# A change to a kernel

A Trainium2 kernel in raw Bass. Each change is traced through the code before it is run; then its result is given, and at the end why.

## The inputs

From the reference program:

~~~python
D_MODEL = 1024
BATCH = 1
SEQ = 1024
DEPTH = 2
N_EVEN = (DEPTH + 1) // 2
N_ODD = DEPTH // 2
DN_ALPHA = (2.0 * DEPTH) ** 0.25
DN_BETA = (8.0 * DEPTH) ** -0.25
RNN_WIDTH = D_MODEL // 2
RNN_HEADS = 8
RNN_HEAD_DIM = RNN_WIDTH // RNN_HEADS
CONV_WIDTH = 4
RG_C = 8.0
MLA_HEADS = 8
MLA_NOPE = 64
MLA_ROPE = 32
MLA_V = 64
MLA_Q_RANK = D_MODEL // 4
MLA_KV_RANK = D_MODEL // 8
MLA_WIDTH = MLA_HEADS * MLA_V
ROPE_THETA = 10000.0
Q_BLOCK = 128
AB_WIDTH = RNN_WIDTH + MLA_WIDTH
AB_IN = RNN_WIDTH + AB_WIDTH + MLA_Q_RANK + MLA_KV_RANK + MLA_ROPE
SSD_INNER = 2 * D_MODEL
SSD_HEAD_DIM = 64
SSD_HEADS = SSD_INNER // SSD_HEAD_DIM
SSD_GROUPS = 4
SSD_STATE = 128
SSD_CHUNK = 128
SSD_CONV_DIM = SSD_INNER + 2 * SSD_GROUPS * SSD_STATE
SSD_IN = SSD_INNER + SSD_CONV_DIM + SSD_HEADS
DEPTH_2 = 1
HEAD_DIM = 64
W_CONV = D_MODEL // 2
W_ATTN = D_MODEL - W_CONV
N_CONV_GROUPS = W_CONV // HEAD_DIM
N_ATTN_HEADS = W_ATTN // HEAD_DIM
CONV_K = 3
D_FF = 4 * D_MODEL
def setup_inputs(seed=0):
    out = dict(first_inputs(seed))
    for name, value in second_inputs(seed + 1).items():
        if name != "x":
            out[name + "_2"] = value
    return out
def setup_inputs(seed=0):
    import zlib
    import numpy as np
    out = dict(_drawn_inputs(seed))
    spreads = {}
    factors = {'ab_gate_a_b': 8.0,
     'ab_gate_x_b': 8.0,
     'mla_q_norm': 8.0,
     'mla_kv_norm': 8.0,
     'ssd_conv_b': 3.063,
     'g_ple_2': 39.678,
     'ab_conv_b': 2.729}
    for name, (base, spread) in spreads.items():
        noise = np.random.default_rng([zlib.crc32(name.encode()), seed]).standard_normal(out[name].shape)
        drawn = base * np.exp(spread * noise) if base else spread * noise
        out[name] = __import__('jax').numpy.asarray(drawn.astype(out[name].dtype))
    for name, factor in factors.items():
        out[name] = (out[name] * factor).astype(out[name].dtype)
    return out
~~~

## The kernel

This version passes the check below. Parts that the changes do not touch are left out, as marked.

~~~python
import concourse.bass as bass
from concourse import mybir
from contextlib import ExitStack
import numpy as np
F32 = mybir.dt.float32
F32R = mybir.dt.float32r
BF16 = mybir.dt.bfloat16
I32 = mybir.dt.int32
ALU = mybir.AluOpType
ACT = mybir.ActivationFunctionType
AX = mybir.AxisListType
P = 128
TOK = 1024
HB = 512
D = 1024
KT = D // P
# ... lines 17 to 22 left out
GROUPS, HPG, PDIM = 4, 8, 64
CHUNKS = TOK // P
SSD_HEADS = GROUPS * HPG
SB_SCALE = 64.0 ** -0.5
# ... lines 27 to 30 left out
N_SSD = 34
SSD_SLABS = 14
N_CORE = N_SSD + 7
N_IN2 = N_SSD + GROUPS * SSD_SLABS
# ... lines 35 to 46 left out
NVEC = _at
C_ID, C_AFTER, C_UPTO, C_ONES, C_BLK, C_NEGQ, C_NEGK, C_NOTLATER, C_NEGS = range(9)
# ... lines 49 to 55 stand in the diff
class Tally:
    def __init__(self, eng, sem, base=0):
        self.eng, self.sem, self.n, self.start = eng, sem, base, 0
    def __call__(self, ins):
        ins.then_inc(self.sem, 1)
        self.n = self.n + 1
    def wait(self):
        self.eng.wait_ge(self.sem, self.n)
    def loop(self, i, per):
        self.start, self.per = self.n, per
        self.n = i * per + self.start
    def end(self, times):
        self.n = self.start + self.per * times
def program(nc, x_t, pos, w, vec, rows, consts, p_t, out):
    ctx = ExitStack()
    with ctx:
        base = [(nc.sbuf_base + 127) // 128 * 128]
        def place(at, name, shape, dt):
            n = int(np.prod(shape[1:])) * (2 if dt == BF16 else 4)
            t = nc.alloc_sbuf_tensor_at(name, shape, dt, offset=at)
            return t, at + (n + 127) // 128 * 128
# ... lines 77 to 79 left out
        def sem(name):
            return ctx.enter_context(nc.semaphore(name))
        def region(specs):
            at, got = base[0], []
            for name, shape, dt in specs:
                t, at = place(at, name, shape, dt)
                got.append(t)
            assert at <= nc.sbuf_usable_end, (at, nc.sbuf_usable_end)
            return got, at
# ... lines 89 to 94 stand in the diff
        VC = sb("VC", [P, NVEC])
# ... lines 96 to 108 stand in the diff
            return pair(p).rearrange("p b t -> p (b t)")
        def col(name, j=0, n=1):
            return VC[:, VEC[name] + j:VEC[name] + j + n]
        (XCH, XCL, R, I_, A_, T_), _ = region([
# ... lines 113 to 115 left out
        (CQH, CQL, CKH, CKL, TRIG, K_, V_, MX, Q_), at = region([
            ("cq_hi", [P, 2, TOK], F32R), ("cq_lo", [P, 2, TOK], F32R), ("ckv_hi", [P, TOK], F32R),
            ("ckv_lo", [P, TOK], F32R), ("trig", [P, TOK], F32), ("mla_k", [P, 2, TOK], F32),
            ("mla_v", [P, 2, KT, P], F32), ("mla_mx", [P, 2, 8], F32), ("mla_q", [P, 2, TOK], F32)])
# ... lines 120 to 126 left out
        AN, _ = place(at, "angle", [P, 2, TOK], F32)
        (XR, TN, SQN, MU, RS), _ = region([
            ("x_again", [P, 2, TOK], F32), ("norm_t", [P, 2, TOK], F32), ("norm_sq", [P, 2, TOK], F32),
            ("norm_mu", [P, TOK], F32), ("norm_rs", [P, TOK], F32)])
        at = base[0]
        XS, at = place(at, "ssd_x", [P, 4, TOK], F32)
        YH, _ = place(base[0], "ssd_y_hi", [P, 4, TOK], F32R)
        YL, _ = place(at, "ssd_y_lo", [P, 4, TOK], F32R)
        Z, at = place(at, "ssd_z", [P, 4, TOK], F32)
        BT, at = place(at, "ssd_b", [P, TOK], F32)
        CT, at = place(at, "ssd_c", [P, TOK], F32)
        DTS, at = place(at, "ssd_dt", [P, 6, CHUNKS * SSD_HEADS], F32)
        AVH, _ = place(at, "ssd_a_upto_hi", [P, HPG, P], F32R)
        AV, at = place(at, "ssd_a_upto", [P, HPG, P], F32)
        E, at = place(at, "ssd_decay", [P, 2, HPG, P], F32)
        CV, _ = place(at, "ssd_conv", [P, 2, TOK], F32)
        XF, at = place(at, "ssd_xdt", [P, 2, HB], F32)
        XFD, at = place(at, "ssd_xdt_decayed", [P, 2, HB], F32)
        BK, at = place(at, "ssd_b_rows", [P, 2, P], F32)
        CB, at = place(at, "ssd_cb", [P, P], F32)
        ST, at = place(at, "ssd_state", [P, HB], F32)
        YR, at = place(at, "ssd_y_rows", [P, 2, HB], F32)
        AVL, at = place(at, "ssd_a_upto_lo", [P, HPG, P], F32R)
        AH, at = place(at, "ssd_a_hi", [P, CHUNKS * SSD_HEADS], F32R)
        AL, at = place(at, "ssd_a_lo", [P, CHUNKS * SSD_HEADS], F32R)
        assert at <= nc.sbuf_usable_end, at
# ... lines 153 to 168 stand in the diff
        PL, at = place(at, "ple_p_lo", [P, 2, TOK], F32R)
        assert at <= nc.sbuf_usable_end, at
# ... lines 171 to 176 left out
        s_w_hi = sem("w_hi_made")
        s_w_ready = sem("w_ready")
# ... lines 179 to 185 stand in the diff
        s_xhi = sem("x_hi_made")
        s_xlo = sem("x_split")
# ... lines 188 to 224 left out
        class Part:
            def __init__(self, sem, base):
                self.sem, self.base = sem, base
            def wait(self, eng, n):
                eng.wait_ge(self.sem, self.base + n)
        def norm_sems(center=False, bias=False, split=True, streamed=False):
# ... lines 231 to 235 left out
        ln2 = norm_sems(True, True, False)
        mix = norm_sems()
        mlp = norm_sems(streamed=True)
# ... lines 239 to 254 stand in the diff
        s_hv = sem("head_variance_steps")
        s_hr = sem("head_roots")
# ... lines 257 to 263 left out
        s_fe = sem("ffn_down_even_added")
# ... lines 265 to 323 left out
            def wait(self, eng, k):
                n = self.n0 + k
                eng.wait_ge(s_evac[n % 2], n // 2 + 1)
        class Down:
            def wait(self, eng, k):
                n = N_PLE - 4 + k // 2
                if k % 2 == 0:
                    eng.wait_ge(s_fe, 4 * FFN_BLOCKS - 4 + k // 2 + 2)
                else:
                    eng.wait_ge(s_evac[n % 2], n // 2 + 1)
        @block.tensor
        def _(pe):
            def product(outs, n, hi, lo, tiles=range(8), first=0, whole=None, ready=None):
                whole = whole or tiles
                slot = n % 2
                for k in tiles:
                    if ready is not None:
                        pe.wait_ge(ready[0], ready[1] + (k - first + 1))
                    for wt, acts in ((w_hi, (hi, lo)), (w_lo, (hi,))):
                        for a in acts:
                            for half in range(2):
                                mm = nc.tensor.matmul(
                                    outs[:, half, :], wt[:, slot, k, :], a[:, k - first, half * HB:(half + 1) * HB],
                                    start=(k == whole[0] and wt is w_hi and a is hi),
                                    stop=(k == whole[-1] and wt is w_lo))
                return mm
# ... lines 350 to 497 left out
            product(pair(N_DT % 2), N_DT, XH, XL, ready=(ln1["lo"].sem, ln1["lo"].base)).then_inc(s_slab, 1)
# ... lines 499 to 576 left out
            def out_slabs(n0, g):
                for q in range(4):
                    n = n0 + q
                    pe.wait_ge(s_w_ready, SSD_SLABS * g + (n + 1))
                    for e in range(2):
# ... lines 582 to 586 left out
                        mm = product(pair(2 + e), n, YH, YL, range(4 * e, 4 * e + 4), 4 * e,
                                     ready=(s_gl, 4 * g) if q == 0 and e == 0 else None)
# ... lines 589 to 614 left out
            def stream(n0, count, hi, lo, ready=None):
                for n in (n0, n0 + 1):
                    take(n)
                    product(pair(n % 2), n, hi, lo, ready=ready if n == n0 else None).then_inc(s_slab, 1)
                with pe.Fori(1, count // 2) as i:
                    for e in range(2):
                        n = n0 + e
# ... lines 622 to 687 stand in the diff
                    pe.wait_ge(s_hv, k - 1)
                for half in range(2):
                    mm = nc.tensor.matmul(PS[:, 4 + 2 * (k % 2) + half, :], CN[:, C_BLK, :], HQ[:, k % 2, half * HB:(half + 1) * HB],
# ... lines 691 to 694 left out
            def up(n0, dyn):
                for q in range(4):
                    n = n0 + q
                    pe.wait_ge(s_w_ready, 2 * dyn + (n + 1) if dyn is not None else n + 1)
                    pe.wait_ge(s_evac[n % 2], dyn + n // 2 if dyn is not None else n // 2)
                    product(pair(n % 2), n, XH, XL,
                            ready=(mlp["lo"].sem, mlp["lo"].base) if dyn is None and q == 0 else None).then_inc(s_slab, 1)
            def down(b, n0, turn, done):
                for q in range(4):
                    n = n0 + q
                    dyn = 0 if turn is None else 8 * turn
# ... lines 706 to 740 left out
            stream(N_PLE + 2, 8, XH, XL, (ple["lo"].sem, ple["lo"].base))
            norm_pe_streamed(fin)
        @block.scalar
        def _(act):
# ... lines 745 to 824 left out
            def exponentials(i, u, following):
                units = [(hf, j) for hf in range(2) for j in range(4 * (hf + 1))]
                for k, (hf, j) in enumerate(units):
                    q0 = max(0, j * P - hf * HB)
# ... lines 829 to 858 left out
            def norm_squares(s, k, streamed=True):
                if k >= 2:
                    s["ss"].wait(act, max(k - 2, 1) if streamed else k - 1)
                nc.scalar.activation(SQN[:, k % 2, :], H[:, k, :], ACT.Square).then_inc(s["sq"].sem, 1)
            def norm_root(s, eps, streamed=True):
# ... lines 864 to 867 left out
                    s["ss"].wait(act, KT)
                inverse_root(RS[:, :], flat(3), D, eps, s["v"].sem, s["v"].base, s["rs"].sem)
# ... lines 870 to 876 stand in the diff
                    else:
                        ready.wait(act, k + 1)
                    norm_squares(s, k, False)
                norm_root(s, EPS5 if bias else EPS6, False)
                for k in range(KT):
                    if not bias:
                        norm_hi(s, k)
# ... lines 884 to 889 stand in the diff
            norm_act(ln1, "ln1_b")
            act.wait_ge(s_slab, N_DT + 1)
            nc.scalar.activation(DTR[0:SSD_HEADS, :], flat(N_DT % 2)[0:SSD_HEADS, :], ACT.Copy).then_inc(s_evac[N_DT % 2], 1)
            act.wait_ge(s_dt, 1)
            e_, ab_ = AV[:, 0:2, :].rearrange("p a b -> p (a b)"), AV[:, 2:4, :].rearrange("p a b -> p (a b)")
            nc.scalar.activation(ab_, DTS[:, 0, :], ACT.Abs).then_inc(s_dta, 1)
            act.wait_ge(s_dta, 1)
            nc.scalar.activation(e_, ab_, ACT.Exp, scale=-1.0).then_inc(s_dta, 1)
            nc.scalar.activation(RW[:, 64:96], RW[:, 32:64], ACT.Exp).then_inc(s_dta, 1)
            nc.scalar.activation(AFTER_R[:, :], CN[:, C_AFTER, :], ACT.Copy).then_inc(s_dta, 1)
# ... lines 900 to 904 left out
            def silu_conv(n, q, g):
                act.wait_ge(s_evac[n % 2], (SSD_SLABS // 2) * g + n // 2 + 1)
                dst = BT[:, :] if q == 0 else CT[:, :] if q == 1 else XS[:, q - 2, :]
# ... lines 908 to 936 left out
            def after(g):
# ... lines 938 to 942 left out
                for m in range(4):
                    act.wait_ge(s_gt, 4 * g + (m + 1))
                    nc.scalar.activation(YH[:, m, :], CV[:, m % 2, :], ACT.Copy).then_inc(s_gh, 1)
# ... lines 946 to 953 left out
                silu_z(N_CORE + 13, 0, 0, g)
# ... lines 955 to 999 stand in the diff
                    if k >= 2:
                        act.wait_ge(s_hs, k - 1)
                    nc.scalar.activation(HQ[:, k % 2, :], src, ACT.Square).then_inc(s_hq, 1)
# ... lines 1003 to 1022 left out
            def up(b, n0, turn):
                dyn, cnt = (0, 4 * b) if turn is None else (16 * turn, 8 * turn + 4 * b)
# ... lines 1025 to 1076 left out
        def _(dve):
# ... lines 1078 to 1261 left out
                    v.tensor_tensor(XL[:, k, :], src, XH_f[:, k, :], ALU.subtract).then_inc(s["lo"].sem, 1)
# ... lines 1263 to 1366 left out
            def conv_tile(n, q, g, cg):
# ... lines 1368 to 1374 left out
                for d in (1, 2, 3):
                    ins = v.scalar_tensor_tensor(out=y[:, d:TOK], in0=src[:, 0:TOK - d], scalar=wcol(3 - d),
# ... lines 1377 to 1382 left out
            def out_tiles(n0, g, centre=None):
                for q in range(4):
# ... lines 1385 to 1389 left out
                    if centre:
                        done = (SSD_SLABS // 2) * g + n // 2 + 1
# ... lines 1392 to 1414 left out
            for tally in (a_t, b_t, c_t, cv):
                tally.end(GROUPS - 1)
            group(GROUPS - 1)
            centre2 = Tally(dve, ln2["c"].sem, ln2["c"].base)
            out_tiles(N_CORE + 3, GROUPS - 1, centre2)
# ... lines 1420 to 1489 stand in the diff
                    if k >= 2:
                        dve.wait_ge(s_hl, k - 1)
                    src = CONV[:, k, :] if k < 4 else ATT[:, k - 4, :]
                    v.scalar_tensor_tensor(out=HT[:, k % 2, :], in0=src, scalar=col("g_co", k), in1=HR[:, k % 2, :],
                                           op0=ALU.mult, op1=ALU.mult).then_inc(s_ht, 1)
                if k:
                    dve.wait_ge(s_hh, k)
                    v.tensor_tensor(XL[:, k - 1, :], HT[:, (k - 1) % 2, :], XH_f[:, k - 1, :], ALU.subtract).then_inc(s_hl, 1)
# ... lines 1498 to 1504 stand in the diff
            norm_dve(mlp, "g_mlp")
            def up_tile(b, q, n, half, cnt):
                dve.wait_ge(s_evac[n % 2], half + n // 2 + 1)
                v.tensor_tensor(FT[:, q % 2, :], FT[:, q % 2, :], FT[:, q % 2, :], ALU.mult).then_inc(s_ff, 1)
                dve.wait_ge(s_fh, cnt + q + 1)
                v.tensor_tensor(UL[:, b % 2, q, :], FT[:, q % 2, :], UH[:, b % 2, q, :].bitcast(F32), ALU.subtract).then_inc(s_fl, 1)
            def down_tiles(n, dyn, done, q):
                dve.wait_ge(s_fo, 4 * done + (q + 1))
                v.tensor_tensor(H[:, 2 * q, :], H[:, 2 * q, :], flat(2), ALU.add).then_inc(s_fe, 1)
                dve.wait_ge(s_slab, 2 * dyn + (n + 1))
                v.tensor_tensor(H[:, 2 * q + 1, :], H[:, 2 * q + 1, :], flat(3), ALU.add).then_inc(s_evac[n % 2], 1)
# ... lines 1516 to 1550 left out
def _layout(inputs):
# ... lines 1552 to 1554 left out
    def slabs(wm, kt):
        K, M = wm.shape
        per = 8 // kt
        a = wm.reshape(K // P // kt, kt, P, M // P // per, per, P)
        return a.transpose(0, 3, 2, 4, 1, 5).reshape(-1, P, 1024)
# ... lines 1560 to 1598 left out
    for g in range(GROUPS):
        out.append(part["z", g])
        if g < GROUPS - 1:
            out += [part["b", g + 1], part["c", g + 1], part["out", g], part["x", g + 1], part["z0", g + 1]]
# ... lines 1603 to 1614 stand in the diff
        if b < FFN_BLOCKS:
            out.append(slabs(up[:, 512 * b:512 * b + 512], 8))
        if b:
            out.append(slabs(down[512 * (b - 1):512 * b], 4))
# ... lines 1619 to 1675 left out
~~~

## The check

Each version is built for the chip and then run in the instruction-level simulator with its race detector on. The run must end, and the outputs must be finite and agree with the reference within bounds. A version can fail by a data race, a semaphore race, a deadlock, NaN or inf, wrong values, a read of memory that it has not written, or a refusal by the build. The simulator fills memory that was never written with NaN and refuses most reads of bytes that still belong to an earlier tile.

## Change 1, to the kernel above

~~~diff
--- before.py
+++ after.py
@@ -49,7 +49,24 @@
 NCONST = 9
 SB_UNITS = [(hf, j) for hf in range(2) for j in range(4 * hf + 3, -1, -1)]
 NU = len(SB_UNITS)
-N_SB = N_IN2 + 12
+SB_ORDER = [("v", 0), ("q", 0), ("k", 0), ("cc", 0), ("cu", 0), ("v", 1), ("q", 1), ("k", 1),
+            ("cb", 0), ("cc", 1), ("v", 2), ("q", 2), ("k", 2), ("cu", 1), ("cb", 1), ("cc", 2),
+            ("v", 3), ("q", 3), ("k", 3), ("cu", 2), ("cb", 2), ("cc", 3), ("cu", 3), ("cb", 3)]
+SB_AT = {key: N_IN2 + _i for _i, key in enumerate(SB_ORDER)}
+SB_BANK_USE = [key for key in SB_ORDER if key[0] != "k"]
+SB_FILL = [
+    [(2, 1), (2, 0), (3, 0), (2, 0), (2, 0), (2, 0), (2, 1), (2, 1), (2, 1), (1, 2), (2, 1), (3, 0), (2, 2), (2, 2)],
+    [(2, 1), (2, 0), (3, 0), (2, 0), (2, 0), (2, 0), (2, 1), (2, 1), (2, 1), (1, 2), (2, 1), (3, 0), (2, 2), (2, 2)],
+    [(2, 1), (2, 1), (2, 1), (3, 0), (2, 1), (1, 2), (2, 1), (3, 1), (3, 1), (3, 1), (3, 1), (3, 0), (2, 2), (2, 2)],
+    [(2, 1), (2, 1), (2, 1), (3, 0), (2, 0), (2, 1), (3, 0), (2, 1), (1, 2), (3, 1), (2, 1), (3, 0), (2, 1), (1, 0)]]
+SB_STEPS = NU + 2
+SB_WIDE = [max(0, j * P - hf * HB) for hf, j in SB_UNITS]
+def sb_finished(m, step, place):
+    done = 24 + sum(a + b for mm in range(m) for a, b in SB_FILL[mm]) + sum(a + b for a, b in SB_FILL[m][:step])
+    done += SB_FILL[m][step][0] if place else 0
+    return [SB_ORDER[n] for n in range(done // 8, (done + SB_FILL[m][step][place]) // 8)]
+def sb_bank_turn(key):
+    return SB_BANK_USE.index(key)
 DT_STEPS = 23
 TWO_PI_PARTS = (6.28125, 0.0019350051879882812, 3.019916050561733e-07)
 MAX_STEPS = {5: (0, 1), 6: (2, 3), 7: (4,), 8: (5,), 9: (6,), 10: (7,)}
@@ -89,6 +106,7 @@
         w_stage = sb("w_stage", [P, 2, 8, P])
         w_hi = sb("w_hi", [P, 2, 8, P], F32R)
         w_lo = sb("w_lo", [P, 2, 8, P], F32R)
+        h_at = base[0]
         H = sb("H", [P, KT, TOK])
         XH = sb("XH", [P, KT, TOK], F32R)
         XL = sb("XL", [P, KT, TOK], F32R)
@@ -96,13 +114,16 @@
         CN = sb("CN", [P, NCONST, P])
         RW = sb("RW", [P, 96])
         ident_b = sb("ident_b", [P, P], BF16)
+        negq_at = base[0]
         negq_b = sb("negq_b", [P, P], BF16)
         negk_b = sb("negk_b", [P, P], BF16)
         SM = sb("SM", [P, 10, 8])
+        after_at = base[0]
         AFTER_R = sb("after_r", [P, P], F32R)
         EPS5, EPS6 = SM[:, 0, 6:7], SM[:, 0, 7:8]
         XH_f, XL_f = XH[:, :, :].bitcast(F32), XL[:, :, :].bitcast(F32)
         PS = ctx.enter_context(nc.psum_tensor("PS", [P, 8, HB], F32))
+        h_kept = nc.dram_tensor("h_kept", (KT, P, TOK), F32, kind="Internal").ap()
         def pair(p):
             return PS[:, 2 * p:2 * p + 2, :]
         def flat(p):
@@ -153,16 +174,32 @@
         SUM2 = YR[:, :, :].rearrange("p a b -> p (a b)")
         DTR = E[:, 1, :, :].rearrange("p h l -> p (h l)")
         DT, ADT, DS, ECS, DEC = (DTS[:, q, :].rearrange("p (c h) -> p c h", h=SSD_HEADS) for q in range(5))
-        (CONV, ATT, QH, KH, VT, VH, SB_L, SB_P, SB_A), at = region([
-            ("conv_out", [P, 4, TOK], F32), ("attn_out", [P, 4, TOK], F32), ("sb_q", [P, TOK], F32), ("sb_k", [P, TOK], F32),
-            ("sb_v_t", [P, TOK], F32), ("sb_v", [P, KT, P], F32), ("sb_log", [P, 2, 2, HB], F32),
-            ("sb_softplus", [P, 3, 2, HB], F32), ("sb_a", [P, 3, 2, HB], F32)])
-        at = base[0] + 48 * 1024
+        CONV, at = place(h_at, "conv_out", [P, 4, TOK], F32)
+        ATT, at = place(at, "attn_out", [P, 4, TOK], F32)
+        assert at == h_at + KT * TOK * 4
+        ZS, at = place(base[0], "sb_z", [P, 3, 2, HB], F32)
+        WL, _ = place(base[0], "sb_weight_lo", [P, 3, 2, HB], F32R)
+        SPL, _ = place(at, "sb_softplus_lo", [P, 3, 2, HB], F32R)
+        SPF, at = place(at, "sb_softplus", [P, 3, 2, HB], F32)
+        SPH, at = place(at, "sb_softplus_hi", [P, 3, 2, HB], F32R)
+        WH, at = place(at, "sb_weight_hi", [P, 2, 2, HB], F32R)
+        QHI, at = place(at, "sb_q_hi", [P, TOK], F32R)
+        QLO, at = place(at, "sb_q_lo", [P, TOK], F32R)
+        KHI, at = place(at, "sb_k_hi", [P, TOK], F32R)
+        KLO, at = place(at, "sb_k_lo", [P, TOK], F32R)
+        VHL, at = place(at, "sb_v_hi_lo", [P, KT, 2, P], F32R)
+        VT, at = place(at, "sb_v_t", [P, TOK], F32)
+        CC, at = place(at, "conv_gated", [P, TOK], F32)
+        OS, at = place(at, "sb_out_low_part", [P, HB], F32)
+        REST_R, at = place(at, "rest_r", [P, P], F32R)
+        assert at <= nc.sbuf_usable_end, at
+        H2, _ = place(base[0] + 32 * 1024, "h_again", [P, KT, TOK], F32)
+        FROM_R, _ = place(after_at, "from_r", [P, P], F32R)
+        negs_b, _ = place(negq_at, "negs_b", [P, P], BF16)
+        at = base[0]
         HQ, at = place(at, "head_sq", [P, 2, TOK], F32)
         HR, at = place(at, "head_rs", [P, 2, TOK], F32)
         HT, at = place(at, "head_t", [P, 2, TOK], F32)
-        CC = SB_P[:, 0, :, :].rearrange("p a b -> p (a b)")
-        CU = SB_P[:, 1, :, :].rearrange("p a b -> p (a b)")
         (FT, UH, UL), _ = region([("ffn_t", [P, 2, TOK], F32), ("ffn_u_hi", [P, 2, 4, TOK], F32R), ("ffn_u_lo", [P, 2, 4, TOK], F32R)])
         PJ, at = place(base[0] + 32 * 1024, "ple_proj", [P, KT, TOK], F32)
         PH, at = place(at, "ple_p_hi", [P, 2, TOK], F32R)
@@ -179,7 +216,6 @@
         s_slab = sem("slab_done")
         s_evac = [sem("evac_even"), sem("evac_odd")]
         s_st_out = [sem("out_stored_even"), sem("out_stored_odd")]
-        s_dg = sem("sb_diagonal_steps")
         block = ctx.enter_context(nc.Block())
         s_x = [sem(f"x_loaded{j}") for j in range(4)]
         s_setup = sem("setup_dve")
@@ -239,16 +275,29 @@
         ple = norm_sems(streamed=True)
         fin = norm_sems(split=False, streamed=True)
         s_cc = sem("conv2_steps")
+        s_hk = sem("h_kept")
+        s_h2 = sem("h_again_loaded")
+        s_mask = sem("sb_masks_made")
+        s_bank = sem("sb_slab_bank_freed")
         s_vt = sem("sb_v_turned")
-        s_vc = sem("sb_v_copied")
+        s_vh = sem("sb_v_hi_made")
+        s_vl = sem("sb_v_split")
+        s_qh = sem("sb_q_hi_made")
+        s_kh = sem("sb_k_hi_made")
+        s_kl = sem("sb_k_split")
         s_z = sem("sb_scores")
+        s_zc = sem("sb_scores_copied")
         s_al = sem("sb_log_steps")
         s_sp = sem("sb_softplus_made")
-        s_ls = sem("sb_log_sigmoid_made")
+        s_sph = sem("sb_softplus_hi_made")
+        s_spl = sem("sb_softplus_split")
         s_su = sem("sb_suffix_sums")
         s_d = sem("sb_log_weights")
         s_w = sem("sb_weights")
+        s_wh = sem("sb_weights_hi_made")
+        s_wl = sem("sb_weights_split")
         s_o = sem("sb_value_products")
+        s_os = sem("sb_output_low_parts")
         s_at = sem("sb_output_copied")
         s_hq = sem("head_squares")
         s_hs = sem("head_square_sums")
@@ -622,66 +671,100 @@
                         pe.wait_ge(s_w_ready, 2 * i + (n + 1))
                         pe.wait_ge(s_evac[n % 2], i + n // 2)
                         product(pair(n % 2), n, hi, lo).then_inc(s_slab, 1)
-            stream(N_IN2, 12, XH, XL, (mix["lo"].sem, mix["lo"].base))
-            with pe.Fori(0, 2) as i:
-                for mm_ in range(2):
-                    def at(per, k):
-                        return (2 * per) * i + (per * mm_ + k)
-                    for q in range(3):
-                        n = N_SB + 3 * mm_ + q
-                        pe.wait_ge(s_w_ready, 6 * i + (n + 1))
-                        pe.wait_ge(s_evac[n % 2], 3 * i + n // 2)
-                        pe.wait_ge(s_at, at(4, 1))
-                        product(pair(n % 2), n, XH, XL).then_inc(s_slab, 1)
-                    for q in range(3):
-                        n = N_SB + 3 * mm_ + q
-                        pe.wait_ge(s_evac[n % 2], 3 * i + n // 2 + 1)
-                    for t in range(KT):
-                        mm = nc.tensor.transpose(PS[:, 6 + t // 4, (t % 4) * P:(t % 4 + 1) * P], VT[:, t * P:(t + 1) * P], CN[:, C_ID, :])
-                    mm.then_inc(s_vt, 1)
-                    pe.wait_ge(s_vc, at(1, 1))
-                    for step in range(-2, NU + 1):
-                        t = step
-                        if 0 <= t < NU:
-                            hf, j = SB_UNITS[t]
-                            q0, first = max(0, j * P - hf * HB), j == 4 * hf + 3
-                            pe.wait_ge(s_sp, at(NU, t + 1))
-                            if first and hf == 1:
-                                pe.wait_ge(s_d, at(NU, 4))
-                            for u in range(2):
-                                mm = nc.tensor.matmul(PS[:, 2 + u, q0:HB], CN[:, C_AFTER, :], SB_P[:, t % 3, u, q0:HB],
-                                                      start=first, stop=True, skip_group_check=True)
-                            mm.then_inc(s_su, 1)
-                        t = step + 2
-                        if t < NU:
-                            hf, j = SB_UNITS[t]
-                            q0 = max(0, j * P - hf * HB)
-                            if t >= 2:
-                                pe.wait_ge(s_ls, at(NU, t - 1))
-                            for u in range(2):
-                                o = slice(64 * u, 64 * u + 64)
-                                mm = nc.tensor.matmul(pair(3 * (t % 2))[:, u, q0:HB], KH[o, j * P:(j + 1) * P],
-                                                      QH[o, hf * HB + q0:(hf + 1) * HB], start=True, stop=True)
-                            mm.then_inc(s_z, 1)
-                        t = step - 1
-                        if t >= 0:
-                            hf, j = SB_UNITS[t]
-                            q0, first = max(0, j * P - hf * HB), j == 4 * hf + 3
-                            pe.wait_ge(s_w, at(NU, t + 1))
-                            if first and hf == 1:
-                                pe.wait_ge(s_at, at(4, 3))
-                            for u in range(2):
-                                mm = nc.tensor.matmul(PS[0:64, 4 + u, q0:HB], VH[:, j, 64 * u:64 * u + 64], SB_A[:, t % 3, u, q0:HB],
-                                                      start=first, stop=True, skip_group_check=True)
-                            mm.then_inc(s_o, 1)
-                        t = step
-                        if 0 <= t < NU and SB_UNITS[t][1] > 0:
-                            hf, j = SB_UNITS[t]
-                            q0 = max(0, j * P - hf * HB)
-                            pe.wait_ge(s_d, at(NU, t + 1))
-                            for u in range(2):
-                                nc.tensor.matmul(PS[:, 2 + u, q0:HB], CN[:, C_UPTO, :], SB_P[:, t % 3, u, q0:HB],
-                                                 start=False, stop=True, skip_group_check=True)
+            sb_outs = {"v": pair(3), "k": pair(0), "q": pair(3), "cc": pair(3), "cu": pair(3), "cb": pair(3)}
+            progress = [0]
+            def sb_pieces(count):
+                for _ in range(count):
+                    i, k = divmod(progress[0], 8)
+                    kind, m = SB_ORDER[i]
+                    n = N_IN2 + i
+                    outs = pair(2) if (kind, m) == ("q", 0) else sb_outs[kind]
+                    if k == 0:
+                        pe.wait_ge(s_w_ready, n + 1)
+                        if kind == "k":
+                            if m:
+                                pe.wait_ge(s_zc, NU * m)
+                        elif i > 1:
+                            pe.wait_ge(s_bank, sb_bank_turn((kind, m)))
+                    mm = product(outs, n, XH, XL, [k], 0, range(8), ready=(mix["lo"].sem, mix["lo"].base + k) if i == 0 else None)
+                    if k == 7:
+                        mm.then_inc(s_slab, 1)
+                    progress[0] += 1
+            def turn_v(m):
+                pe.wait_ge(s_bank, sb_bank_turn(("v", m)) + 1)
+                pe.wait_ge(s_d, NU * m) if m else None
+                for t in range(KT):
+                    mm = nc.tensor.transpose(PS[:, 2 + t // 4, (t % 4) * P:(t % 4 + 1) * P], VT[:, t * P:(t + 1) * P], CN[:, C_ID, :])
+                mm.then_inc(s_vt, 1)
+            def sb_scores(m, t):
+                (hf, j), q0, T = SB_UNITS[t], SB_WIDE[t], NU * m + t
+                if t == 0:
+                    pe.wait_ge(s_kl, m + 1)
+                pe.wait_ge(s_zc, T) if T else None
+                for kk, qq in ((KHI, QHI), (KLO, QHI), (KHI, QLO)):
+                    for u in range(2):
+                        o = slice(64 * u, 64 * u + 64)
+                        mm = nc.tensor.matmul(PS[:, u, q0:HB], kk[o, j * P:(j + 1) * P], qq[o, hf * HB + q0:(hf + 1) * HB],
+                                              start=(kk is KHI and qq is QHI), stop=(qq is QLO and j < 4 * hf), skip_group_check=True)
+                if j >= 4 * hf:
+                    for u in range(2):
+                        mm = nc.tensor.matmul(PS[:, u, q0:q0 + P], ident_b[:, :], negs_b[:, :], start=False, stop=True, skip_group_check=True)
+                mm.then_inc(s_z, 1)
+            def sb_suffix(m, t):
+                (hf, j), q0, T = SB_UNITS[t], SB_WIDE[t], NU * m + t
+                first = j == 4 * hf + 3
+                pe.wait_ge(s_spl, T + 1)
+                if t == 0:
+                    pe.wait_ge(s_vl, m + 1)
+                elif first:
+                    pe.wait_ge(s_d, T)
+                for src in (SPH, SPL):
+                    for u in range(2):
+                        mm = nc.tensor.matmul(PS[:, 2 + u, q0:HB], FROM_R[:, :], src[:, T % 3, u, q0:HB],
+                                              start=(first and src is SPH), stop=True, skip_group_check=True)
+                mm.then_inc(s_su, 1)
+            def sb_carry(m, t):
+                (hf, j), q0, T = SB_UNITS[t], SB_WIDE[t], NU * m + t
+                if j == 0:
+                    return
+                pe.wait_ge(s_d, T + 1)
+                for src in (SPH, SPL):
+                    for u in range(2):
+                        nc.tensor.matmul(PS[:, 2 + u, q0:HB], REST_R[:, :], src[:, T % 3, u, q0:HB],
+                                         start=False, stop=True, skip_group_check=True)
+            def sb_values(m, t):
+                (hf, j), q0, T = SB_UNITS[t], SB_WIDE[t], NU * m + t
+                first = j == 4 * hf + 3
+                pe.wait_ge(s_wl, T + 1)
+                if first:
+                    pe.wait_ge(s_at, 4 * m + 2 * hf) if m or hf else None
+                for src, slot in ((WH, T % 2), (WL, T % 3)):
+                    for u in range(2):
+                        mm = nc.tensor.matmul(PS[:, 4 + u, q0:HB], VHL[:, j, u, :], src[:, slot, u, q0:HB],
+                                              start=(first and src is WH), stop=True, skip_group_check=True)
+                mm.then_inc(s_o, 1)
+            sb_pieces(24)
+            turn_v(0)
+            pe.wait_ge(s_mask, 3)
+            for m in range(4):
+                for step in range(SB_STEPS):
+                    early, late = SB_FILL[m][step]
+                    if step == 0:
+                        sb_pieces(early)
+                    if step < NU:
+                        sb_scores(m, step)
+                    if step:
+                        sb_pieces(early)
+                    if 1 <= step <= NU:
+                        sb_suffix(m, step - 1)
+                    if step >= 2:
+                        sb_values(m, step - 2)
+                    if step == NU + 1 and m < 3:
+                        turn_v(m + 1)
+                    sb_pieces(late)
+                    if 1 <= step <= NU:
+                        sb_carry(m, step - 1)
+            assert progress[0] == 8 * len(SB_ORDER)
             for k in range(8):
                 pe.wait_ge(s_hq, k + 1)
                 if k >= 2:
@@ -870,7 +953,7 @@
             def norm_hi(s, k):
                 s["t"].wait(act, k + 1)
                 nc.scalar.activation(XH[:, k, :], TN[:, k % 2, :], ACT.Copy).then_inc(s["hi"].sem, 1)
-            def norm_act(s, bias=None, split=True, ready=None):
+            def norm_act(s, bias=None, split=True, ready=None, keep=False):
                 for k in range(KT):
                     if bias:
                         s["c"].wait(act, k + 9)
@@ -884,6 +967,11 @@
                         continue
                     s["t"].wait(act, k + 1)
                     nc.scalar.activation(H[:, k, :], TN[:, k % 2, :], ACT.Identity, bias=col(bias, k)).then_inc(s["h"].sem, 1)
+                    if keep:
+                        for k_ in (k - 1, k)[k == 0:1 + (k == KT - 1)]:
+                            if k_ >= 0:
+                                s["h"].wait(act, k_ + 1)
+                                act.dma_start(h_kept[k_, :, :], H[:, k_, :]).then_inc(s_hk, 16)
                     if split:
                         s["h"].wait(act, k + 1)
                         nc.scalar.activation(XH[:, k, :], H[:, k, :], ACT.Copy).then_inc(s["hi"].sem, 1)
@@ -955,45 +1043,73 @@
             core(GROUPS - 1)
             after(GROUPS - 1)
             ln2["c"].wait(act, 8)
-            norm_act(ln2, "ln2_b", False)
+            norm_act(ln2, "ln2_b", False, keep=True)
             norm_act(mix, None, True, ln2["h"])
-            def copy_slab(n, dst, dyn=0, half=0, scale=1.0):
-                act.wait_ge(s_slab, dyn + (n + 1))
-                nc.scalar.activation(dst, flat(n % 2), ACT.Copy, scale=scale).then_inc(s_evac[n % 2], 1)
+            nc.scalar.activation(REST_R[:, :], CN[:, C_NOTLATER, :], ACT.Copy).then_inc(s_mask, 1)
+            def sb_copies(key):
+                kind, m = key
+                act.wait_ge(s_slab, SB_AT[key] + 1)
+                if kind == "v":
+                    nc.scalar.activation(VT[:, :], flat(3), ACT.Copy).then_inc(s_bank, 1)
+                elif kind == "q":
+                    nc.scalar.activation(QHI[:, :], flat(3 if m else 2), ACT.Copy, scale=SB_SCALE).then_inc(s_qh, 1)
+                elif kind == "k":
+                    nc.scalar.activation(KHI[:, :], flat(0), ACT.Copy).then_inc(s_kh, 1)
+                elif kind == "cc":
+                    if m:
+                        act.wait_ge(s_cc, 4 * m - 1)
+                    nc.scalar.activation(CC[:, :], flat(3), ACT.Copy).then_inc(s_bank, 1)
+            def v_hi(m):
+                act.wait_ge(s_vt, m + 1)
+                nc.scalar.activation(VHL[:, :, :, 0:64].rearrange("p t u d -> p (t u) d"),
+                                     PS[:, 2:4, :].rearrange("p b (x d) -> p (b x) d", d=64), ACT.Copy).then_inc(s_vh, 1)
+            def low_parts(m, hf):
+                act.wait_ge(s_o, NU * m + (4 if hf == 0 else NU))
+                if m or hf:
+                    act.wait_ge(s_at, 4 * m + 2 * hf)
+                nc.scalar.activation(OS[64:128, :], PS[64:128, 4, :], ACT.Copy).then_inc(s_os, 1)
+                nc.scalar.activation(OS[0:64, :], PS[64:128, 5, :], ACT.Copy).then_inc(s_os, 1)
+            for key in SB_ORDER[:3]:
+                sb_copies(key)
+            v_hi(0)
+            nc.scalar.preload_act_table_set("natural_log_exp_and_others")
             for m in range(4):
-                if m:
-                    act.wait_ge(s_cc, 4 * m - 3)
-                copy_slab(N_IN2 + 3 * m, CC)
-            with act.Fori(0, 2) as i:
-                for mm_ in range(2):
-                    def at(per, k):
-                        return (2 * per) * i + (per * mm_ + k)
-                    for q, dst in enumerate((QH, KH, VT)):
-                        copy_slab(N_SB + 3 * mm_ + q, dst[:, :], 6 * i, 3 * i, SB_SCALE if q == 0 else 1.0)
-                    act.wait_ge(s_vt, at(1, 1))
-                    nc.scalar.activation(VH[:, :, :].rearrange("p t d -> p (t d)"), flat(3), ACT.Copy).then_inc(s_vc, 1)
-                    nc.scalar.preload_act_table_set("natural_log_exp_and_others")
-                    for step in range(-2, NU):
-                        t = step
-                        if t >= 0:
-                            hf, j = SB_UNITS[t]
-                            q0 = max(0, j * P - hf * HB)
-                            act.wait_ge(s_d, at(NU, t + 1))
-                            nc.scalar.activation(SB_A[:, t % 3, :, q0:HB], SB_A[:, t % 3, :, q0:HB], ACT.Exp).then_inc(s_w, 1)
-                        t = step + 2
-                        if t < NU:
-                            hf, j = SB_UNITS[t]
-                            q0 = max(0, j * P - hf * HB)
-                            z, l = pair(3 * (t % 2))[:, :, q0:HB], SB_L[:, t % 2, :, q0:HB]
-                            act.wait_ge(s_z, at(NU, t + 1))
-                            if t >= 2:
-                                act.wait_ge(s_sp, at(NU, t - 1))
-                            nc.scalar.activation(l, z, ACT.Abs).then_inc(s_al, 1)
-                            act.wait_ge(s_al, at(3 * NU, 3 * t + 1))
-                            nc.scalar.activation(l, l, ACT.Exp, scale=-1.0).then_inc(s_al, 1)
-                            act.wait_ge(s_al, at(3 * NU, 3 * t + 2))
-                            nc.scalar.activation(l, l, ACT.Ln, bias=1.0).then_inc(s_al, 1)
-            act.wait_ge(s_at, 17)
+                for step in range(SB_STEPS):
+                    if step < NU:
+                        q0, T = SB_WIDE[step], NU * m + step
+                        z, l = ZS[:, T % 3, :, q0:HB], SPF[:, T % 3, :, q0:HB]
+                        act.wait_ge(s_zc, T + 1)
+                        nc.scalar.activation(l, z, ACT.Abs).then_inc(s_al, 1)
+                    for key in sb_finished(m, step, 0):
+                        sb_copies(key)
+                    if step < NU:
+                        act.wait_ge(s_al, 3 * T + 1)
+                        nc.scalar.activation(l, l, ACT.Exp, scale=-1.0).then_inc(s_al, 1)
+                        act.wait_ge(s_al, 3 * T + 2)
+                        nc.scalar.activation(l, l, ACT.Ln, bias=1.0).then_inc(s_al, 1)
+                    if 1 <= step <= NU:
+                        q1, T1 = SB_WIDE[step - 1], NU * m + step - 1
+                        a = ZS[:, T1 % 3, :, q1:HB]
+                        act.wait_ge(s_d, T1 + 1)
+                        nc.scalar.activation(a, a, ACT.Exp).then_inc(s_w, 1)
+                    if step < NU:
+                        act.wait_ge(s_sp, T + 1)
+                        nc.scalar.activation(SPH[:, T % 3, :, q0:HB], l, ACT.Copy).then_inc(s_sph, 1)
+                    if 1 <= step <= NU:
+                        act.wait_ge(s_w, T1 + 1)
+                        if T1 >= 2:
+                            act.wait_ge(s_o, T1 - 1)
+                        nc.scalar.activation(WH[:, T1 % 2, :, q1:HB], a, ACT.Copy).then_inc(s_wh, 1)
+                    if step in (5, NU + 1):
+                        low_parts(m, int(step > 5))
+                    if step == NU + 1 and m < 3:
+                        v_hi(m + 1)
+                    for key in sb_finished(m, step, 1):
+                        sb_copies(key)
+            act.wait_ge(s_at, 16)
+            act.wait_ge(s_bank, len(SB_BANK_USE))
+            for k in range(0, KT, 2):
+                act.dma_start(H2[:, k:k + 2, :], h_kept[k:k + 2, :, :].rearrange("k p t -> p k t")).then_inc(s_h2, 16)
             for k in range(9):
                 if k < 8:
                     src = CONV[:, k, :] if k < 4 else ATT[:, k - 4, :]
@@ -1420,70 +1536,87 @@
             norm_dve(ln2, "ln2_g", center=centre2, split=False, keep=True)
             norm_dve(mix, "g_mix")
             cc = Tally(dve, s_cc)
+            v.tensor_scalar(FROM_R[:, :], CN[:, C_NOTLATER, :], -1.0, 1.0, ALU.mult, ALU.add).then_inc(s_mask, 1)
+            v.tensor_copy(negs_b[:, :], CN[:, C_NEGS, :]).then_inc(s_mask, 1)
+            def sb_lows(key):
+                kind, m = key
+                if kind == "q":
+                    dve.wait_ge(s_qh, m + 1)
+                    v.scalar_tensor_tensor(out=QLO[:, :], in0=flat(3 if m else 2), scalar=SB_SCALE, in1=QHI[:, :].bitcast(F32),
+                                           op0=ALU.mult, op1=ALU.subtract).then_inc(s_bank, 1)
+                elif kind == "k":
+                    dve.wait_ge(s_kh, m + 1)
+                    v.tensor_tensor(KLO[:, :], flat(0), KHI[:, :].bitcast(F32), ALU.subtract).then_inc(s_kl, 1)
+                elif kind == "cu":
+                    y = CONV[:, m, :]
+                    dve.wait_ge(s_slab, SB_AT[key] + 1)
+                    dve.wait_ge(s_bank, sb_bank_turn(key))
+                    v.tensor_tensor(CC[:, :], flat(3), CC[:, :], ALU.mult).then_inc(s_bank, 1)
+                    if m == 0:
+                        dve.wait_ge(s_hk, 16 * KT)
+                    dve.wait_ge(s_bank, sb_bank_turn(key) + 1)
+                    cc(v.tensor_scalar(y, CC[:, :], col("c2_w", 8 + m), None, ALU.mult)); cc.wait()
+                    for d in (1, 2):
+                        cc(v.scalar_tensor_tensor(out=y[:, d:TOK], in0=CC[:, 0:TOK - d], scalar=col("c2_w", 4 * (2 - d) + m),
+                                                  in1=y[:, d:TOK], op0=ALU.mult, op1=ALU.add)); cc.wait()
+                elif kind == "cb":
+                    y = CONV[:, m, :]
+                    dve.wait_ge(s_slab, SB_AT[key] + 1)
+                    v.tensor_tensor(y, flat(3), y, ALU.mult).then_inc(s_bank, 1)
+                    cc(v.memset(SM[:, 3, 0:1], 0.0))
+            def v_lo(m):
+                dve.wait_ge(s_vh, m + 1)
+                v.tensor_tensor(VHL[:, :, :, 64:128].rearrange("p t u d -> p (t u) d"),
+                                PS[:, 2:4, :].rearrange("p b (x d) -> p (b x) d", d=64),
+                                VHL[:, :, :, 0:64].bitcast(F32).rearrange("p t u d -> p (t u) d"), ALU.subtract).then_inc(s_vl, 1)
+            def add_parts(m, hf):
+                dve.wait_ge(s_os, 4 * m + 2 * hf + 2)
+                if m == 0 and hf == 0:
+                    dve.wait_ge(s_hk, 16 * KT)
+                for u in range(2):
+                    low = OS[64:128, :] if u == 0 else OS[0:64, :]
+                    v.tensor_tensor(ATT[64 * u:64 * u + 64, m, hf * HB:(hf + 1) * HB], PS[0:64, 4 + u, :], low, ALU.add).then_inc(s_at, 1)
+            def weights_lo(m, t):
+                q0, T = SB_WIDE[t], NU * m + t
+                dve.wait_ge(s_wh, T + 1)
+                v.tensor_tensor(WL[:, T % 3, :, q0:HB], ZS[:, T % 3, :, q0:HB], WH[:, T % 2, :, q0:HB].bitcast(F32),
+                                ALU.subtract).then_inc(s_wl, 1)
+            v.memset(SM[:, 5, 0:1], 0.0).then_inc(s_fe, 1)
+            sb_lows(("q", 0))
+            sb_lows(("k", 0))
+            v_lo(0)
             for m in range(4):
-                n = N_IN2 + 3 * m
-                y = CONV[:, m, :]
-                dve.wait_ge(s_evac[n % 2], n // 2 + 1)
-                dve.wait_ge(s_slab, n + 2)
-                cc(v.tensor_tensor(CU, flat((n + 1) % 2), CC, ALU.mult)); cc.wait()
-                v.tensor_scalar(y, CU, col("c2_w", 8 + m), None, ALU.mult).then_inc(s_evac[(n + 1) % 2], 1)
-                dve.wait_ge(s_evac[(n + 1) % 2], (n + 1) // 2 + 1)
-                for d in (1, 2):
-                    cc(v.scalar_tensor_tensor(out=y[:, d:TOK], in0=CU[:, 0:TOK - d], scalar=col("c2_w", 4 * (2 - d) + m),
-                                              in1=y[:, d:TOK], op0=ALU.mult, op1=ALU.add)); cc.wait()
-                dve.wait_ge(s_slab, n + 3)
-                v.tensor_tensor(y, flat(n % 2), y, ALU.mult).then_inc(s_evac[n % 2], 1)
-                dve.wait_ge(s_evac[n % 2], n // 2 + 2)
-                cc(v.memset(SM[:, 3, 0:1], 0.0))
-            dg = Tally(dve, s_dg)
-            v.memset(SM[:, 4, 0:1], 0.0).then_inc(s_at, 1)
-            v.memset(SM[:, 5, 0:1], 0.0).then_inc(s_fe, 1)
-            with dve.Fori(0, 2) as i:
-                dg.loop(i, 32)
-                for mm_ in range(2):
-                    def at(per, k):
-                        return (2 * per) * i + (per * mm_ + k)
-                    def over_heads(c):
-                        return CN[:, c, :].unsqueeze(1).to_broadcast([P, 2, P])
-                    def copy_out(t):
-                        hf = SB_UNITS[t][0]
-                        dve.wait_ge(s_o, at(NU, t + 1))
-                        for u in range(2):
-                            a = ATT[64 * u:64 * u + 64, bass.ds(2 * i + mm_, 1), hf * HB:(hf + 1) * HB].rearrange("p o t -> p (o t)")
-                            v.tensor_copy(a, PS[0:64, 4 + u, :]).then_inc(s_at, 1)
-                    for step in range(-1, NU):
-                        t = step
-                        if t >= 0:
-                            hf, j = SB_UNITS[t]
-                            q0 = max(0, j * P - hf * HB)
-                            ls = SB_A[:, t % 3, :, q0:HB]
-                            dve.wait_ge(s_su, at(NU, t + 1))
-                            v.tensor_tensor(ls, ls, PS[:, 2:4, q0:HB], ALU.subtract).then_inc(s_d, 1)
-                        if t >= 1 and SB_UNITS[t - 1][1] == 0:
-                            copy_out(t - 1)
-                        t = step + 1
-                        if t < NU:
-                            hf, j = SB_UNITS[t]
-                            q0 = max(0, j * P - hf * HB)
-                            z, l = pair(3 * (t % 2))[:, :, q0:HB], SB_L[:, t % 2, :, q0:HB]
-                            sp, ls = SB_P[:, t % 3, :, :], SB_A[:, t % 3, :, :]
-                            dve.wait_ge(s_al, at(3 * NU, 3 * t + 3))
-                            if t >= 3:
-                                dve.wait_ge(s_o, at(NU, t - 2))
-                            ins = v.scalar_tensor_tensor(out=sp[:, :, q0:HB], in0=z, scalar=0.0, in1=l, op0=ALU.max, op1=ALU.add)
-                            if j >= 4 * hf:
-                                dg(ins); dg.wait()
-                                v.tensor_tensor(ls[:, :, q0:HB], z, sp[:, :, q0:HB], ALU.subtract).then_inc(s_ls, 1)
-                                dve.wait_ge(s_ls, at(NU, t + 1))
-                                v.tensor_tensor(sp[:, :, q0:q0 + P], sp[:, :, q0:q0 + P], over_heads(C_NOTLATER), ALU.mult).then_inc(s_sp, 1)
-                                dg(v.tensor_tensor(ls[:, :, q0:q0 + P], ls[:, :, q0:q0 + P], over_heads(C_NEGS), ALU.add)); dg.wait()
-                            else:
-                                ins.then_inc(s_sp, 1)
-                                dve.wait_ge(s_sp, at(NU, t + 1))
-                                v.tensor_tensor(ls[:, :, q0:HB], z, sp[:, :, q0:HB], ALU.subtract).then_inc(s_ls, 1)
-                                dve.wait_ge(s_ls, at(NU, t + 1))
-                    copy_out(NU - 1)
-            dg.end(2)
+                for step in range(SB_STEPS):
+                    if step < NU:
+                        q0, T = SB_WIDE[step], NU * m + step
+                        z = ZS[:, T % 3, :, q0:HB]
+                        dve.wait_ge(s_z, T + 1)
+                        if T >= 3:
+                            dve.wait_ge(s_o, T - 2)
+                        v.tensor_copy(z, PS[:, 0:2, q0:HB]).then_inc(s_zc, 1)
+                    if step >= 2:
+                        weights_lo(m, step - 2)
+                    for key in sb_finished(m, step, 0):
+                        sb_lows(key)
+                    if 1 <= step <= NU:
+                        q1, T1 = SB_WIDE[step - 1], NU * m + step - 1
+                        d_ = ZS[:, T1 % 3, :, q1:HB]
+                        dve.wait_ge(s_su, T1 + 1)
+                        v.tensor_tensor(d_, d_, PS[:, 2:4, q1:HB], ALU.subtract).then_inc(s_d, 1)
+                    if step < NU:
+                        sp = SPF[:, T % 3, :, q0:HB]
+                        dve.wait_ge(s_al, 3 * T + 3)
+                        v.scalar_tensor_tensor(out=sp, in0=z, scalar=0.0, in1=sp, op0=ALU.max, op1=ALU.add).then_inc(s_sp, 1)
+                        dve.wait_ge(s_sph, T + 1)
+                        v.tensor_tensor(SPL[:, T % 3, :, q0:HB], sp, SPH[:, T % 3, :, q0:HB].bitcast(F32), ALU.subtract).then_inc(s_spl, 1)
+                    if step in (5, NU + 1):
+                        add_parts(m, int(step > 5))
+                    if step == NU + 1 and m < 3:
+                        v_lo(m + 1)
+                    for key in sb_finished(m, step, 1):
+                        sb_lows(key)
+            for e in range(2):
+                v.memset(SM[:, 4 + 4 * e, 0:1], 0.0).then_inc(s_evac[e], 12)
             for k in range(9):
                 if k < 8:
                     dve.wait_ge(s_hr, k + 1)
@@ -1498,7 +1631,9 @@
             for k in range(KT):
                 n = N_OUT2 + k
                 dve.wait_ge(s_slab, n + 1)
-                v.tensor_tensor(H[:, k, :], H[:, k, :], flat(n % 2), ALU.add).then_inc(s_evac[n % 2], 1)
+                if k == 0:
+                    dve.wait_ge(s_h2, 16 * KT // 2)
+                v.tensor_tensor(H[:, k, :], H2[:, k, :], flat(n % 2), ALU.add).then_inc(s_evac[n % 2], 1)
                 if k:
                     add_squares(mlp, k - 1)
             add_squares(mlp, KT - 1)
@@ -1603,12 +1738,10 @@
         else:
             out.append(part["out", g])
     w2 = f["w_in_2"][0]
-    for m in range(4):
-        for o in (512, 1024, 0):
-            out.append(slabs(w2[:, o + 128 * m:o + 128 * m + 128], 8))
-    for m in range(4):
-        for o in (1536, 2048, 2560):
-            out.append(slabs(w2[:, o + 128 * m:o + 128 * m + 128], 8))
+    first = {"cb": 0, "cc": 512, "cu": 1024, "q": 1536, "k": 2048, "v": 2560}
+    for kind, m in SB_ORDER:
+        o = first[kind] + 128 * m
+        out.append(slabs(w2[:, o:o + 128], 8))
     out.append(slabs(f["w_out_2"][0], 8))
     up, down = f["w_up_2"][0], f["w_down_2"][0]
     for b in range(FFN_BLOCKS + 1):
~~~

### Trace

1. The diff, hunk by hunk.
- Constants: N_SB goes. SB_ORDER (24 slabs), SB_AT, SB_BANK_USE (20 entries), SB_FILL and the helpers come in.
- SBUF: `h_at`, `negq_at` and `after_at` record offsets, and DRAM `h_kept` is new. CONV/ATT now lie over H. ZS/WL and SPF/SPL are alias pairs; SPH, WH, QHI, QLO, KHI, KLO, VHL, VT, CC, OS and REST_R follow. H2 sits at base+32K. HQ/HR/HT move to base.
- Semaphores: s_dg, s_vc and s_ls go. s_bank, s_hk, s_h2, s_mask, s_zc, s_spl, s_wl, s_os and others come.
- PE: the 12-slab stream and the Fori give way to `sb_pieces`, `turn_v`, `sb_scores`, `sb_suffix`, `sb_carry` and `sb_values`. Banks 0-1 hold scores and k, 2-3 suffix sums and turned v, 4-5 values and q0, 6-7 the other slabs.
- ACT: `keep` stores H, then come new copies, the splits and the H2 reload.
- DVE: lows, z copy, differences, `add_parts`, two 12-step increments of s_evac, and H rebuilt from H2.
- `_layout`: slabs follow SB_ORDER.

2. Do the fill counts close? Row 0 gives 3+2+3+2+2+2+3+3+3+3+3+3+4+4 = 40. Row 1 is the same, row 2 gives 48 and row 3 gives 40. With the first 24 the total is 192 = 8*24, so `assert progress[0] == 8 * len(SB_ORDER)` holds. Slab k1 occupies pieces 56..63, in steps 12 and 13 of m=0, after the last scores (step 11) and behind `pe.wait_ge(s_zc, NU * m)` = 12.

3. Space: ZS 12288, SPF 24576, SPH 36864, WH 45056, Q and K to 61440, VHL 69632, VT 73728, CC 77824, OS 79872, REST_R 80384. The SSD layout already reaches 81408 from the same base, so the assert is met.

4. Keeping H. The slice `(k - 1, k)[k == 0:1 + (k == KT - 1)]` is empty at k=0, gives k-1 for 1..6, and gives 6 and 7 at k=7. That is eight stores, 128 on s_hk. The first write over H comes in `cu` m=0 or `add_parts(0, 0)`, each behind `dve.wait_ge(s_hk, 16 * KT)`. The reload makes four DMAs, 64 in all, and DVE waits for `16 * KT // 2` = 64. Both waits take a full total.

5. First PE trips of the new code. `sb_pieces(24)` starts at progress 0, so i=0, kind v, m=0, n=N_IN2, outs pair(3). The call is
`product(outs, n, XH, XL, [k], 0, range(8), ready=(mix["lo"].sem, mix["lo"].base + k) if i == 0 else None)`.
The signature is `product(outs, n, hi, lo, tiles=range(8), first=0, whole=None, ready=None)`, so tiles=[k], first=0 and whole=range(8). Inside stands
`pe.wait_ge(ready[0], ready[1] + (k - first + 1))`.
Does `ready[1]` already carry k? It does: the caller passes base+k, and the body adds k-0+1. The waited value is base+2k+1.
- k=0: base+1.
- k=1: base+3.
- k=2: base+5.
- k=3: base+7.
- k=4: base+9.
- k=7: base+15.

6. How many increments does mix["lo"] receive? `v.tensor_tensor(XL[:, k, :], src, XH_f[:, k, :], ALU.subtract).then_inc(s["lo"].sem, 1)` adds one per tile, so KT = 8 for this norm. The removed call `stream(N_IN2, 12, XH, XL, (mix["lo"].sem, mix["lo"].base))` reached base+8 at k=7, which agrees with eight. The wait at k=4 asks for base+9.

7. Could a different source supply the ninth? `Part` holds a semaphore and a base, so norms may share one; `norm_sems` is largely left out. The next later user is the mlp norm, since ln2 has split False and mix is followed by mlp. On DVE the mlp norm comes after the whole attention section. DVE first reaches `sb_lows(("q", 0))`, which waits for s_qh ≥ 1. ACT increments s_qh only after `act.wait_ge(s_slab, SB_AT[key] + 1)` for v0 and then q0. s_slab for v0 comes from `if k == 7: mm.then_inc(s_slab, 1)`, behind the k=4 wait on PE. The ring is PE (lo ≥ base+9) → DVE mlp norm → s_qh → ACT → s_slab of v0 → PE. The wait cannot be met whether or not the semaphore is shared: if it is not, nothing adds a ninth.

8. Is the offset perhaps cancelled by `first`? `first` is 0 and must be so, since `a[:, k - first, ...]` has to index tile k. In the out-slab call, `ready=(s_gl, 4 * g)` carries no k. Nothing cancels it.

9. The remaining places, briefly.
- pair(3) turns: cu0 starts at step 3 behind s_bank ≥ 3, met by the cc0 copy in ACT's step 2; v1 starts late in step 6 behind s_bank ≥ 4, met by DVE's cu0 product in step 6 place 0. No cycle there.
- z slot: the write of ZS[T%3] follows `dve.wait_ge(s_o, T - 2)`, so values T-3 have read WL. SPF[T%3] is rewritten after scores T, which PE issues after carry T-3, and the TensorE page states that matmuls complete in order.
- Banks 2-3: the carry waits for s_d T+1, the first suffix of hf=1 for s_d T, `turn_v` for s_d NU*m, and the suffix at t=0 for s_vl. This orders PE against ACT and DVE per bank, as the PSUM page demands.
- `add_parts` has one SBUF and one PSUM input; the Vector page's start-partition refusal compares SBUF inputs only.
- s_evac: 24 slabs would have given 12 to each parity, and the two memsets give 12 each. The skill's Key Constraints speak of compute increments of 1; whether a memset may add 12 is not settled by the printed lines, and execution would not get that far.
- s_cc: 3 per cu and 1 per cb; cc1 waits for 3, cc2 for 7, cc3 for 11, all met.
- FROM_R = 1 - NOTLATER is right only if NOTLATER is strict. The constant's values are left out.

10. Weighing. The wait for base+9 at k=4 of slab v0 cannot be met on any schedule, and it is met before all of the attention work. The unconfirmed points (the increment by 12, the mask's strictness) lie behind it or are only possible. The forecast is a hang: PE stands at the fifth piece of the first slab, ACT at s_slab for v0, and DVE at s_qh.

Verdict before the run: it deadlocks (chance of passing: 4 in 100).

### Result

The version deadlocked.

~~~text
DeadlockException: Deadlock detected!
simulate(): machine quiescent with 64 timeline(s) still parked — deadlock:
  core 0 I-10844: parked on SemWait { wait: SyncWait { sync_type: semaphore, id: 109, ant_name: Some("slab_done"), wait_mode: sem_ge_imm, wait_value: Some(91), wait_reg: None }, receive_overhead_ns: 8 }
  core 0 I-13951: parked on SemWait { wait: SyncWait { sync_type: semaphore, id: 173, ant_name: Some("sb_q_hi_made"), wait_mode: sem_ge_imm, wait_value: Some(1), wait_reg: None }, receive_overhead_ns: 7 }
[cut]
~~~

## Trying a fix

Step 5 found it: `sb_pieces` adds k to the base and `product` adds k + 1. ACT's `slab_done` wait for 91 is v0's slab, and DVE's `sb_q_hi_made` wait for 1 is q0; the cut message hides PE's wait. The caller must pass the bare base.

~~~diff
--- before.py
+++ after.py
@@ -687,5 +687,5 @@
                         elif i > 1:
                             pe.wait_ge(s_bank, sb_bank_turn((kind, m)))
-                    mm = product(outs, n, XH, XL, [k], 0, range(8), ready=(mix["lo"].sem, mix["lo"].base + k) if i == 0 else None)
+                    mm = product(outs, n, XH, XL, [k], 0, range(8), ready=(mix["lo"].sem, mix["lo"].base) if i == 0 else None)
                     if k == 7:
                         mm.then_inc(s_slab, 1)
~~~

With the bare base, piece k of v0 waits for base + k + 1, so the eighth piece asks for base + 8, which the mix norm supplies. The turns of `s_bank` and the three engines' step orders then close. The build has already accepted the increment by 12. Untested code after the first slab, such as the strictness of `C_NOTLATER` and the partition-shifted `add_parts`, may still hide a second fault, but none shows in the printed lines. Chance of passing: 88 in 100.

The patched version passed the check.

The run confirms that the bare base removes the deadlock and that nothing else in the change fails the check; the patched version was not run on a chip. The patch cures the fault: each piece of v0 still waits for its own split tile, and the change gives up nothing. No other printed call adds the tile index to `ready`. That PE's wait belongs to this message was deduced from the code.

## Why change 1 failed

The rule comes from the code: a wait must not ask for more increments than can come before it. Before the change, one `product` call covered all eight tiles with the plain base, so the tile index entered the target once, inside `product`. A chip would be harmed too: the Trainium skill's page on debugging hangs lists unsatisfiable semaphore waits among the causes (not run).

The trace in hindsight. The forecast of a deadlock was right. Steps 5 and 6 decided it, and they hold. Step 7's claim about who else may raise the semaphore rests on the left-out body of `norm_sems`; the deadlock bears it out. The open doubts of step 9, the memset that adds 12 to s_evac and the strictness of C_NOTLATER, are settled for the build and the simulator: the patched version keeps both and passes. A pass says nothing of the chip.

To carry over. When a loop inside a helper is split into calls with one index each, work out the helper's semaphore target for a middle and the last index, to see that the index is not added by both caller and helper, and compare it with the total increments.
